# Tail of the MLP unit order, and the early load of the next quarter's input tiles (order, buffers, scratch, load points)

A Trainium2 kernel in raw Bass, reviewed for correctness before it was run.

## The reference

~~~python
import math
import jax, jax.numpy as jnp
from jax import lax
import numpy as np
D_MODEL = 1024
BATCH = 1
SEQ = 2048
DEPTH = 1
DEC_BATCH = 8
DEC_SEQ = 8
PAST_LEN = 16384
PAGE_SIZE = 128
MIX_W = D_MODEL
N_HEADS_ATT = 8
N_KV_HEADS = 2
HEAD_DIM_ATT = 64
GQA_GROUP = N_HEADS_ATT // N_KV_HEADS
ATT_W = N_HEADS_ATT * HEAD_DIM_ATT
WINDOW = 128
ATT_BLOCK = WINDOW
NUM_BUCKETS = 32
MAX_DISTANCE = 128
N_HEADS_MLSTM = 4
DV_MLSTM = (MIX_W - ATT_W) // N_HEADS_MLSTM
DK_MLSTM = DV_MLSTM // 2
MLSTM_W = N_HEADS_MLSTM * DV_MLSTM
MLSTM_CHUNK = 64
D_FF = 4 * D_MODEL
EPS = 1e-6
SPLIT_SIZES = (ATT_W, N_KV_HEADS * HEAD_DIM_ATT, N_KV_HEADS * HEAD_DIM_ATT,
               N_HEADS_MLSTM * DK_MLSTM, N_HEADS_MLSTM * DK_MLSTM, MLSTM_W, MLSTM_W,
               2 * N_HEADS_MLSTM)
IN_COLS = sum(SPLIT_SIZES)
kernel_name = 'hymba_swa_sink_mlstm_decode_step'
def rmsnorm(x, g):
    xf = x.astype(jnp.float32)
    y = xf * lax.rsqrt(jnp.mean(xf * xf, axis=-1, keepdims=True) + EPS)
    return (y * g.astype(jnp.float32)).astype(x.dtype)
def t5_bucket(dist):
    max_exact = NUM_BUCKETS // 2
    d = jnp.maximum(dist, 0)
    ratio = jnp.maximum(d, 1).astype(jnp.float32) / max_exact
    large = max_exact + (jnp.log(ratio) / math.log(MAX_DISTANCE / max_exact)
                         * (NUM_BUCKETS - max_exact)).astype(jnp.int32)
    large = jnp.minimum(large, NUM_BUCKETS - 1)
    return jnp.where(d < max_exact, d, large)
def in_projection(x, g_norm, w_in, b_gates):
    h = rmsnorm(x, g_norm)
    z = jnp.einsum('btd,dc->btc', h, w_in)
    idx = list(np.cumsum(SPLIT_SIZES)[:-1])
    qa, ka, va, qm, km, vm, om, gates = jnp.split(z, idx, axis=-1)
    B, T = x.shape[:2]
    qa = qa.reshape(B, T, N_KV_HEADS, GQA_GROUP, HEAD_DIM_ATT)
    ka = ka.reshape(B, T, N_KV_HEADS, HEAD_DIM_ATT)
    va = va.reshape(B, T, N_KV_HEADS, HEAD_DIM_ATT)
    qm = qm.reshape(B, T, N_HEADS_MLSTM, DK_MLSTM)
    km = km.reshape(B, T, N_HEADS_MLSTM, DK_MLSTM) * (DK_MLSTM ** -0.5)
    vm = vm.reshape(B, T, N_HEADS_MLSTM, DV_MLSTM)
    om = jax.nn.sigmoid(om.reshape(B, T, N_HEADS_MLSTM, DV_MLSTM))
    g = gates.astype(jnp.float32) + b_gates.astype(jnp.float32)
    ig = g[..., :N_HEADS_MLSTM]
    lf = jax.nn.log_sigmoid(g[..., N_HEADS_MLSTM:])
    return qa, ka, va, qm, km, vm, om, ig, lf
def attend_sinks(q, k, v, dist, valid, sinks, rel_bias):
    tq, tk = dist.shape
    s = jnp.einsum('...qhgd,...khd->...hgqk', q, k).astype(jnp.float32) * (HEAD_DIM_ATT ** -0.5)
    bias = rel_bias[t5_bucket(dist)].astype(jnp.float32)
    bias = bias.transpose(2, 0, 1).reshape(N_KV_HEADS, GQA_GROUP, tq, tk)
    s = jnp.where(valid, s + bias, -jnp.inf)
    sink = sinks.astype(jnp.float32).reshape(N_KV_HEADS, GQA_GROUP, 1, 1)
    m = jnp.maximum(s.max(axis=-1, keepdims=True), sink)
    p = jnp.exp(s - m)
    p = p / (p.sum(axis=-1, keepdims=True) + jnp.exp(sink - m))
    return jnp.einsum('...hgqk,...khd->...qhgd', p.astype(v.dtype), v)
def swa_prompt(qa, ka, va, sinks, rel_bias):
    B, S = qa.shape[:2]
    nb = S // ATT_BLOCK
    qb = qa.reshape(B, nb, ATT_BLOCK, N_KV_HEADS, GQA_GROUP, HEAD_DIM_ATT)
    def band(a):
        ab = a.reshape(B, nb, ATT_BLOCK, N_KV_HEADS, HEAD_DIM_ATT)
        prev = jnp.concatenate([jnp.zeros_like(ab[:, :1]), ab[:, :-1]], axis=1)
        return jnp.concatenate([prev, ab], axis=2)
    kk, vv = band(ka), band(va)
    qi = jnp.arange(ATT_BLOCK)[:, None]
    kj = jnp.arange(2 * ATT_BLOCK)[None, :]
    dist = qi + ATT_BLOCK - kj
    in_win = (dist >= 0) & (dist <= WINDOW)
    has_prev = (jnp.arange(nb)[:, None, None] > 0) | (kj >= ATT_BLOCK)[None]
    valid = (in_win[None] & has_prev)[None, :, None, None]
    o = attend_sinks(qb, kk, vv, dist, valid, sinks, rel_bias)
    return o.reshape(B, S, ATT_W)
def swa_sample(qa, ka, va, ck, cv, sinks, rel_bias):
    B, T = qa.shape[:2]
    W = ck.shape[1]
    kk = jnp.concatenate([ck.astype(ka.dtype), ka], axis=1)
    vv = jnp.concatenate([cv.astype(va.dtype), va], axis=1)
    dist = (W + jnp.arange(T))[:, None] - jnp.arange(W + T)[None, :]
    valid = (dist >= 0) & (dist <= WINDOW)
    o = attend_sinks(qa, kk, vv, dist, valid, sinks, rel_bias)
    return o.reshape(B, T, ATT_W), kk[:, -W:], vv[:, -W:]
def mlstm_chunk(carry, inp):
    C, n, m = carry
    q, k, v, ig, lf = inp
    L = q.shape[-2]
    tri = jnp.tril(jnp.ones((L, L), dtype=bool))
    b = jnp.cumsum(lf, axis=-1)
    logD = jnp.where(tri, b[..., :, None] - b[..., None, :] + ig[..., None, :], -jnp.inf)
    m_t = jnp.maximum(b + m[..., None], logD.max(axis=-1))
    D = jnp.exp(logD - m_t[..., None])
    inter = jnp.exp(b + m[..., None] - m_t)
    S = jnp.einsum('bhtd,bhsd->bhts', q, k) * D
    num = inter[..., None] * jnp.einsum('bhtd,bhde->bhte', q, C) + jnp.einsum('bhts,bhse->bhte', S, v)
    den = inter * jnp.einsum('bhtd,bhd->bht', q, n) + S.sum(axis=-1)
    h = num / jnp.maximum(jnp.abs(den), jnp.exp(-m_t))[..., None]
    m_new = m_t[..., -1]
    w = jnp.exp(b[..., -1:] - b + ig - m_new[..., None])
    decay = jnp.exp(b[..., -1] + m - m_new)
    C_new = decay[..., None, None] * C + jnp.einsum('bhs,bhsd,bhse->bhde', w, k, v)
    n_new = decay[..., None] * n + jnp.einsum('bhs,bhsd->bhd', w, k)
    return (C_new, n_new, m_new), h
def mlstm_sequence(q, k, v, ig, lf, C0, n0, m0):
    B, T = q.shape[:2]
    L = math.gcd(T, MLSTM_CHUNK)
    nc = T // L
    def to_chunks(a):
        a = a.astype(jnp.float32).reshape((B, nc, L, N_HEADS_MLSTM) + a.shape[3:])
        return jnp.moveaxis(a, (1, 3), (0, 2))
    xs = (to_chunks(q), to_chunks(k), to_chunks(v), to_chunks(ig), to_chunks(lf))
    carry0 = (C0.astype(jnp.float32), n0.astype(jnp.float32), m0.astype(jnp.float32))
    carry, h = lax.scan(mlstm_chunk, carry0, xs)
    h = jnp.moveaxis(h, (0, 2), (1, 3)).reshape(B, T, N_HEADS_MLSTM, DV_MLSTM)
    return h, carry
def merge_heads(att, h_m, o_m, g_att, g_m, w_out):
    B, T = att.shape[:2]
    a = rmsnorm(att, g_att)
    hm = o_m.astype(jnp.float32) * h_m
    hm = rmsnorm(hm, g_m.reshape(N_HEADS_MLSTM, DV_MLSTM)).reshape(B, T, MLSTM_W).astype(a.dtype)
    mix = jnp.concatenate([a, hm], axis=-1)
    return jnp.einsum('btc,cd->btd', mix, w_out)
def channel_mlp(x, g, w_up, w_down):
    h = rmsnorm(x, g)
    u = jnp.maximum(jnp.einsum('btd,df->btf', h, w_up), 0)
    return jnp.einsum('btf,fd->btd', u * u, w_down)
def setup_inputs(seed: int = 0) -> dict:
    key = jax.random.key(seed)
    ks = jax.random.split(key, 24)
    f32 = jnp.float32
    nrm = lambda k, shape, scale: scale * jax.random.normal(k, shape, f32)
    win_cache = min(WINDOW, PAST_LEN)
    return {
        'x_prompt': nrm(ks[0], (BATCH, SEQ, D_MODEL), 1.0),
        'x_sample': nrm(ks[1], (DEC_BATCH, DEC_SEQ, D_MODEL), 1.0),
        'cache_k_win': nrm(ks[2], (DEPTH, DEC_BATCH, win_cache, N_KV_HEADS, HEAD_DIM_ATT), 1.0),
        'cache_v_win': nrm(ks[3], (DEPTH, DEC_BATCH, win_cache, N_KV_HEADS, HEAD_DIM_ATT), 1.0),
        'state_C': nrm(ks[4], (DEPTH, DEC_BATCH, N_HEADS_MLSTM, DK_MLSTM, DV_MLSTM), 0.3),
        'state_n': nrm(ks[5], (DEPTH, DEC_BATCH, N_HEADS_MLSTM, DK_MLSTM), 0.3),
        'state_m': 1.0 + nrm(ks[6], (DEPTH, DEC_BATCH, N_HEADS_MLSTM), 0.5),
        'rel_bias': nrm(ks[7], (NUM_BUCKETS, N_HEADS_ATT), 0.5),
        'norm_mix': 1.0 + nrm(ks[8], (DEPTH, D_MODEL), 0.02),
        'w_in': nrm(ks[9], (DEPTH, D_MODEL, IN_COLS), D_MODEL ** -0.5),
        'b_gates': jnp.concatenate([nrm(ks[10], (DEPTH, N_HEADS_MLSTM), 0.1),
                                    3.0 + nrm(ks[11], (DEPTH, N_HEADS_MLSTM), 0.1)], axis=-1),
        'attn_sinks': nrm(ks[12], (DEPTH, N_HEADS_ATT), 0.5),
        'norm_attn_out': 1.0 + nrm(ks[13], (DEPTH, ATT_W), 0.02),
        'norm_mlstm_out': 1.0 + nrm(ks[14], (DEPTH, MLSTM_W), 0.02),
        'w_out': nrm(ks[15], (DEPTH, MIX_W, D_MODEL), MIX_W ** -0.5),
        'norm_mlp': 1.0 + nrm(ks[16], (DEPTH, D_MODEL), 0.02),
        'w_up': nrm(ks[17], (DEPTH, D_MODEL, D_FF), D_MODEL ** -0.5),
        'w_down': nrm(ks[18], (DEPTH, D_FF, D_MODEL), D_FF ** -0.5),
        'norm_final': 1.0 + nrm(ks[19], (D_MODEL,), 0.02),
    }
def reference(x_prompt, x_sample, cache_k_win, cache_v_win, state_C, state_n, state_m,
              rel_bias, norm_mix, w_in, b_gates, attn_sinks, norm_attn_out, norm_mlstm_out,
              w_out, norm_mlp, w_up, w_down, norm_final):
    yp, ys = x_prompt, x_sample
    Bp, S = yp.shape[:2]
    win_p = min(WINDOW, S)
    kwp, vwp, Cp_l, np_l, mp_l = [], [], [], [], []
    kws, vws, Cs_l, ns_l, ms_l = [], [], [], [], []
    for l in range(DEPTH):
        qa, ka, va, qm, km, vm, om, ig, lf = in_projection(yp, norm_mix[l], w_in[l], b_gates[l])
        att = swa_prompt(qa, ka, va, attn_sinks[l], rel_bias)
        C0 = jnp.zeros((Bp, N_HEADS_MLSTM, DK_MLSTM, DV_MLSTM), jnp.float32)
        n0 = jnp.zeros((Bp, N_HEADS_MLSTM, DK_MLSTM), jnp.float32)
        m0 = jnp.zeros((Bp, N_HEADS_MLSTM), jnp.float32)
        hm, (Cp, npv, mp) = mlstm_sequence(qm, km, vm, ig, lf, C0, n0, m0)
        yp = yp + merge_heads(att, hm, om, norm_attn_out[l], norm_mlstm_out[l], w_out[l])
        yp = yp + channel_mlp(yp, norm_mlp[l], w_up[l], w_down[l])
        kwp.append(ka[:, -win_p:])
        vwp.append(va[:, -win_p:])
        Cp_l.append(Cp)
        np_l.append(npv)
        mp_l.append(mp)
        qa, ka, va, qm, km, vm, om, ig, lf = in_projection(ys, norm_mix[l], w_in[l], b_gates[l])
        att, kw_new, vw_new = swa_sample(qa, ka, va, cache_k_win[l], cache_v_win[l], attn_sinks[l], rel_bias)
        hm, (Cs, nsv, msv) = mlstm_sequence(qm, km, vm, ig, lf, state_C[l], state_n[l], state_m[l])
        ys = ys + merge_heads(att, hm, om, norm_attn_out[l], norm_mlstm_out[l], w_out[l])
        ys = ys + channel_mlp(ys, norm_mlp[l], w_up[l], w_down[l])
        kws.append(kw_new)
        vws.append(vw_new)
        Cs_l.append(Cs)
        ns_l.append(nsv)
        ms_l.append(msv)
    y_prompt = rmsnorm(yp, norm_final)
    y_sample = rmsnorm(ys, norm_final)
    return (y_prompt, y_sample,
            jnp.stack(kwp), jnp.stack(vwp), jnp.stack(Cp_l), jnp.stack(np_l), jnp.stack(mp_l),
            jnp.stack(kws), jnp.stack(vws), jnp.stack(Cs_l), jnp.stack(ns_l), jnp.stack(ms_l))
_drawn_inputs = setup_inputs
def setup_inputs(seed=0):
    import zlib
    import numpy as np
    out = dict(_drawn_inputs(seed))
    spreads = {}
    factors = {'attn_sinks': 8.0,
     'norm_attn_out': 5.334,
     'norm_mlstm_out': 5.588,
     'norm_mlp': 3.784,
     'norm_final': 2.839}
    for name, (base, spread) in spreads.items():
        noise = np.random.default_rng([zlib.crc32(name.encode()), seed]).standard_normal(out[name].shape)
        drawn = base * np.exp(spread * noise) if base else spread * noise
        out[name] = __import__('jax').numpy.asarray(drawn.astype(out[name].dtype))
    for name, factor in factors.items():
        out[name] = (out[name] * factor).astype(out[name].dtype)
    return out
~~~

## The kernel before

This version passed the check below.

Parts that the change does not touch are left out, as marked.

~~~python
import math
from contextlib import ExitStack
import concourse.bass as bass
from concourse import mybir
F32 = mybir.dt.float32
F32R = mybir.dt.float32r
I32 = mybir.dt.int32
ALU = mybir.AluOpType
ACT = mybir.ActivationFunctionType
AX_X = mybir.AxisListType.X
P = 128
D = 1024
KT = D // P
SEQ = 2048
DECB, DECT = 8, 8
NS = DECB * DECT
H, KVH, DH = 8, 2, 64
GQ = H // KVH
WIN = 128
HM, DK, DV = 4, 64, 128
FF = 4 * D
NBUCKET = 32
EPS = 1e-6
LEAST = -3e38
MASKED = -1e30
C_QA, C_KA, C_VA, C_QM, C_KM, C_VM = 0, 512, 640, 768, 1024, 1280
C_GATES = 2304
NQ = 4
TQ = SEQ // NQ
BLK = TQ // P
TMAX = TQ + NS
QI, QM = NQ - 2, NQ - 1
FM_TILES = [(0, 1), (2, 3), (4,), (5, 6), (7,), (8,)]
FM_COLS = [C_QA, C_QA + 256, C_KA, C_QM, C_KM, C_KM + P]
N_FM = 9
TMW = 290
N_TM = 4
AHEAD = P + 2 * HM
FC = 512
NC = FF // FC
U_F, U_T, U_O, U_M = 0, 6, 10, 14
UNITS = U_M + 4 * NC
PIECES = 2 * UNITS
RAW = 3
UNIT_BUFS = 2
WMAX = KT * TMW
FORM = 512
T_ALL = 6424
T_SECOND = 4376
RING = 9
N_PLAIN = 2
def unit_of(u):
    if u < U_T:
        return "F", u, P * len(FM_TILES[u])
    if u < U_O:
        return "T", u - U_T, TMW
    if u < U_M:
        return "O", u - U_O, 512
    return "M", u - U_M, 256
def dmas_of(u):
    return 3 if u == U_T else 1
MLP_ORDER = [("U", 0, 0), ("U", 0, 1)]
for _c in range(1, NC):
    MLP_ORDER += [(kind, _c - (kind == "D"), half) for half in range(2) for kind in "UD"]
MLP_ORDER += [("D", NC - 1, 0), ("D", NC - 1, 1)]
def mlp_unit(u):
    return MLP_ORDER[u - U_M]
def seven(u):
    if not U_M <= u < UNITS:
        return None
    kind, c, half = mlp_unit(u)
    return 2 * c + half - N_PLAIN if kind == "U" and 2 * c + half >= N_PLAIN else None
N_SEVEN = sum(seven(u) is not None for u in range(UNITS))
FORMS_OF = "A11 A12 S1 S2 S4 S3 A22".split()
def plain_before(u):
    return 2 * sum(seven(v) is None for v in range(u))
PLAIN = plain_before(UNITS)
def ring_at(u):
    return sum(4 if seven(v) is None else 7 for v in range(U_M, u))
RING_USER = [(u, f) for u in range(U_M, UNITS) for f in range(4 if seven(u) is None else 7)]
def raw_of(q, p):
    return (q * PIECES + p) % RAW
LANDED, _n = [], [0] * RAW
for _p in range(NQ * PIECES):
    _n[_p % RAW] += dmas_of(_p % PIECES // 2)
    LANDED.append(_n[_p % RAW])
S_IN = 16 * (1 + 16 + 32 + H)
PER_VEC, PER_ACT = 79, 2
SX_SSQ, SX_ROOT = 1, 2
WARM = 36
ACT_LAST = 2
SX_NORMED, SX_GAINED, SX_SPLIT = 6, 6, 10
# ... lines 93 to 115 left out
def op_end(NT, i):
    return max(o for o, (unit, _) in enumerate(op_order(NT)) if unit == i) + 1
def u_before(NN, c):
    return N_PLAIN * 2 * NN + 2 * (2 * c - N_PLAIN) if c else 0
def up_order(u, NN):
# ... lines 121 to 123 left out
STATE_BANKS = (2, 3, 6, 7)
def hymba_layer(nc, x_prompt, x_sample, cache_k_win, cache_v_win, state_C, state_n, state_m, rel_bias,
# ... lines 126 to 130 left out
    with ctx:
        def sb(name, shape, dt=F32, where=ctx):
            return where.enter_context(nc.sbuf_tensor(name, shape, dt))
        def other(name, shape, dt):
            with nc.sbuf_tensor(name, shape, dt) as t:
# ... lines 136 to 159 left out
        PT = sb("PT", [P, 4, 4 * P])
# ... lines 161 to 173 left out
        DT = sb("DT", [P, HM, P], where=phase)
        ST = sb("ST", [P, HM, P], where=phase)
# ... lines 176 to 222 left out
        ps = [ctx.enter_context(nc.psum_tensor(f"ps{b}", [P, 512], F32)) for b in range(8)]
        bias_line = nc.dram_tensor("bias_line", [H, 3 * P], F32, kind="Internal").ap()
        bias_dram = nc.dram_tensor("bias_rows", [H, P, 3 * P], F32, kind="Internal").ap()
        def signal(name, per, first=0, extra=0):
            return Signal(ctx.enter_context(nc.semaphore(name)), per, first, extra)
# ... lines 228 to 303 left out
        def y_tile(j):
            if j % 4 < 2:
                return xn_tile(j)
            return PT[:, 2 * (j % 2):2 * (j % 2) + 2, :].rearrange("p a b -> p (a b)")
        def xn_tile(j):
            return wide[:, 4 * (j % 2):4 * (j % 2) + 4, :].rearrange("p a b -> p (a b)")
        def y_tile_last(j):
# ... lines 311 to 329 left out
        def mlp_walk(step):
            for u in range(U_M, UNITS):
                step(u, *mlp_unit(u))
        def piece_view(q, u, k):
            return raw[raw_of(q, 2 * u + k)][:, 0:4 * 256].rearrange("p (a b) -> p a b", b=256)
        def form_src(q, u, name):
            if name[0] == "S":
                return PT[:, int(name[1]) - 1, :].rearrange("p (a b) -> p a b", b=P)
            phi, kappa = int(name[1]) - 1, int(name[2]) - 1
            return piece_view(q, u, kappa)[:, :, phi * P:(phi + 1) * P]
# ... lines 340 to 347 left out
        def ring_free(eng, q, u, f):
            NT, NN = len(tokens_of(q == QM)[1]), len(tokens_of(q == QM)[2])
# ... lines 350 to 355 left out
            if seven(v) is not None:
                eng.wait_ge(m_done.sem, m_done.at(q, 7 * seven(v) + g + 1))
            elif kind == "U":
                eng.wait_ge(up_out.sem, up_out.at(q, 2 * NN * (half + 1)))
# ... lines 360 to 372 left out
        HT = TQ // 2
        def staging(last):
            T, ws = (TMAX, HT + NS) if last else (TQ, HT)
            line = flat(wide)
            c_at = [line[:, i * T:(i + 1) * T] for i in range(2)]
            at = 2 * T + ws
            s1, r6, h5, s5 = (line[:, a:b] for a, b in ((2 * T, at), (at, at + HT), (at + HT, at + 2 * HT), (at + 2 * HT, at + 2 * HT + NS)))
            return ws, c_at, s1, r6, h5, s5
        def x_flat(last):
            w = TMAX + NS if last else TMAX
            starts = (4 * w, 8 * w + (2 * TQ if last else 4 * TMAX))
            return [x_all[:, at:at + 4 * v].rearrange("p (k t) -> p k t", k=4) for at, v in zip(starts, (w, TMAX))]
        def t_forms(last):
            def part(at, w):
                return t_all[:, at:at + 4 * w].rearrange("p (k t) -> p k t", k=4)
            w = HT + NS if last else HT
            second = 8 * w if last else T_SECOND
            t2_lo = part(16 * w, HT) if last else x1_forms[:, BLK, :].rearrange("p (k t) -> p k t", k=4)
            return {"T1": (part(0, w), part(4 * w, w)), "T4": (part(second, w), part(second + 4 * w, w)),
                    "T2": (kk_forms[:, :, P:P + TQ].rearrange("p r (a t) -> p r a t", a=2), t2_lo),
                    "T3": (a_hi[:, 0:4, 0:HT], a_lo[:, 0:4, 0:HT])}
        def t_src(last, name):
            one, two = x_flat(last)
            end = TMAX if last else TQ
            return {"T1": one[:, :, HT:end], "T3": one[:, :, 0:HT], "T2": two[:, :, 0:HT], "T4": two[:, :, HT:end]}[name]
        def product_bank(at, n):
            return ps[(7 * at + n + 2) % 4]
        def ahead_tile(j):
            return PT[:, 2 * j:2 * j + 2, :].rearrange("p a b -> p (a b)") if j < 2 else xn_tile(j)
        def spare():
            return t_plain[:, 0:D]
        def turned_bank(q, n):
            return n % 4
        def first_bank(n):
            return 2 + n % 5
        def first_part(k):
            return slice(k % 2 * 2 * P, (k % 2 + 1) * 2 * P)
        def score_at(h):
            return 2 * (h % 2) + h // GQ, (h // 2) % 2 * 2 * P
        def turned_at(b):
            return b // 2 + 2 * (b % 2)
        def o_plan(last):
            return [(1, 1), (1, 1), (1, 2), (1, 1)] if last else [(1, 1)] * (BLK - 1) + [(1, 0)]
        def root_count(last, j):
            return 2 + j + 1
        def ahead(j):
            return P, j % 2, slice(j * P, (j + 1) * P)
        def ahead_stats(b, k):
            return st[:, 224 + 4 * k + 2 * b:226 + 4 * k + 2 * b]
        def sx_stat(k):
            return st[0:NS, 148 + k:149 + k]
        def last_read(half, n):
            return 2 * (BLK + 1) * (NC - 1) + half * (BLK + 1) + n
        def sink_share(j):
            return st[:, 72 + 8 * (j % 2):80 + 8 * (j % 2)]
        def values_at(g):
# ... lines 429 to 437 left out
        def tmp_tile(n):
            return PT[:, n % 2, :]
        @block.sync
        def _(sp):
# ... lines 442 to 500 left out
        def _(pool):
# ... lines 502 to 529 left out
            for q in range(QM):
# ... lines 531 to 535 left out
                if q < QI:
                    pool.wait_ge(m_done.sem, m_done.at(q, 7 * N_SEVEN))
                    bias_again()
            pool.wait_ge(split.sem, split.at(QI, 2 * BLK))
            pool.wait_ge(h_sq.sem, h_sq.at(QI, BLK))
            pool.memset(s_bias, MASKED).then_inc(s_bias0.sem, 1)
            with nc.allow_non_contiguous_dma("n, and short rows of the bias"):
# ... lines 543 to 547 left out
                for g in range(KVH):
                    for half in range(2):
                        for b4 in range(4):
# ... lines 551 to 556 left out
                            pool.dma_start(s_bias[rs, 2 * g + half, c:c + DECT], src).then_inc(s_in.sem, 16)
                pool.wait_ge(m_done.sem, m_done.at(QI, 7 * N_SEVEN))
                bias_again()
                pool.dma_start(x1[0:NS, BLK, :], x_sample.rearrange("b t d -> (b t) d")).then_inc(x_in[BLK].sem, 16)
                pool.wait_ge(dn_out.sem, dn_out.at(QI, 2 * BLK * (NC - 1)))
                pool.dma_start(ck, cache_k_win[0].rearrange("b w g d -> w b (g d)")).then_inc(s_ck.sem, 16)
                pool.wait_ge(dn_out.sem, dn_out.at(QM, 0))
# ... lines 564 to 601 left out
        def _(eng):
            def unit_used(eng, q, last, u):
                kind, n, w = unit_of(u)
                T, tiles, splits = tokens_of(q == (QI if kind in ("F", "T") else QM))
                NT, NN = len(tiles), len(splits)
# ... lines 607 to 616 left out
            def split_act(eng, q, last, u, k):
# ... lines 618 to 627 left out
                if k == 0:
                    if u == 0 and q:
                        unit_used(eng, q - 1, last, UNITS - 2)
                    elif u == 1:
                        eng.wait_ge(dn_out.sem, dn_out.at(q, 0))
# ... lines 633 to 659 left out
            def square_tile(q, NT, k):
                n = norm_order(NT)[k]
                R = NS if n == BLK else P
                eng.wait_ge(op_read.sem, op_read.at(q, op_order(NT).index((3, n)) + 1))
                eng.wait_ge(ssq.sem, ssq.at(q, k))
                eng.activation(PT[0:R, 2:4, :].rearrange("p a b -> p (a b)"), x1[0:R, n, :], ACT.Square, accum_out=st[0:R, n:n + 1]).then_inc(ssq.sem, 1)
                eng.wait_ge(ssq.sem, ssq.at(q, k + 1))
                eng.activation(st[0:R, 16 + n:17 + n], st[0:R, n:n + 1], ACT.Sqrt, bias=eps_col[0:R, :], scale=1.0 / D).then_inc(guess.sem, 1)
            def high_tile(q, NT, k):
                n = norm_order(NT)[k]
                R = NS if n == BLK else P
# ... lines 671 to 677 left out
            def final_squares(q):
                for j in range(BLK):
                    eng.wait_ge(dn_read.sem, dn_read.at(q, 2 * NC * BLK))
                    eng.wait_ge(ssq.sem, ssq.at(q, BLK + j))
                    eng.activation(PT[:, 2:4, :].rearrange("p a b -> p (a b)"), x1[:, j, :], ACT.Square, accum_out=st[:, j:j + 1]).then_inc(ssq.sem, 1)
                eng.wait_ge(var.sem, var.at(q, 4))
                eng.activation(st[:, 16:16 + BLK], st[:, 8:8 + BLK], ACT.Sqrt).then_inc(guess.sem, 1)
            def half_square(q, j):
                R = NS if j == BLK else P
                eng.wait_ge(dn_read.sem, dn_read.at(q, last_read(0, j + 1)))
                eng.wait_ge(ssq.sem, ssq.at(q, BLK + 1 + j))
                eng.activation(spare()[0:R, 0:512], x1[0:R, j, 0:512], ACT.Square, accum_out=st[0:R, j:j + 1]).then_inc(ssq.sem, 1)
            def final_square(q, n):
                j, R = down_tiles(True, UNITS - 1)[n]
                eng.wait_ge(dn_read.sem, dn_read.at(q, last_read(1, n + 1)))
                eng.wait_ge(ssq.sem, ssq.at(q, 2 * (BLK + 1) + n))
                eng.activation(spare()[0:R, 0:512], x1[0:R, j, 512:D], ACT.Square, accum_out=st[0:R, 32 + j:33 + j]).then_inc(ssq.sem, 1)
                eng.wait_ge(ssq.sem, ssq.at(q, 2 * (BLK + 1) + n + 1))
                eng.wait_ge(normed.sem, normed.at(q, BLK + 2))
                eng.activation(st[0:R, 16 + j:17 + j], st[0:R, 32 + j:33 + j], ACT.Sqrt, bias=st[0:R, 40 + j:41 + j], scale=1.0 / D).then_inc(guess.sem, 1)
            def final_scale(q, n):
                j, R = down_tiles(True, UNITS - 1)[n]
                eng.wait_ge(normed.sem, normed.at(q, BLK + 2 + n + 1))
                eng.activation(y_tile_last(j)[0:R, 0:512], y_tile_last(j)[0:R, 0:512], ACT.Copy, scale=st[0:R, 132 + j:133 + j]).then_inc(act.sem, 1)
            def store_y(q, j, src):
                R = NS if j == BLK else P
                dst = y_sample.rearrange("b t d -> (b t) d") if j == BLK else y_prompt[0, bass.ds(q * TQ + j * P, P), :]
                eng.wait_ge(y_made.sem, y_made.at(q, j + 1))
                eng.dma_start(dst, src[0:R, :]).then_inc(y_out[j % 2].sem, 16)
            def load_ahead(q, j):
                _, slot, _ = ahead(j)
                if j < 2:
                    eng.wait_ge(f_split.sem, f_split.at(q - 1, 7 * N_SEVEN))
                else:
                    eng.wait_ge(u_split.sem, u_split.at(q - 1, u_before(1, NC)))
                eng.dma_start(ahead_tile(j), x_prompt[0, bass.ds(q * TQ + j * P, P), :]).then_inc(nx_in[slot].sem, 16)
            def stats_ahead(q, b):
                eng.wait_ge(m_done.sem, m_done.at(q, 0))
                for j in (2 * b, 2 * b + 1):
                    _, slot, _ = ahead(j)
                    eng.wait_ge(nx_in[slot].sem, nx_in[slot].at(q, 16 * (j // 2 + 1)))
                    eng.wait_ge(nx_ssq.sem, nx_ssq.at(q, j))
                    eng.activation(spare(), ahead_tile(j), ACT.Square, accum_out=st[:, 224 + j:225 + j]).then_inc(nx_ssq.sem, 1)
                eng.wait_ge(nx_var.sem, nx_var.at(q, b + 1))
                eng.activation(ahead_stats(b, 2), ahead_stats(b, 1), ACT.Sqrt).then_inc(nx_root.sem, 1)
            def first_square(j):
                eng.wait_ge(x_in[j].sem, x_in[j].at(0, 16))
                eng.wait_ge(nx_ssq.sem, nx_ssq.at(0, j))
                eng.activation(PT[:, 2:4, :].rearrange("p a b -> p (a b)"), x1[:, j, :], ACT.Square, accum_out=st[:, 224 + j:225 + j]).then_inc(nx_ssq.sem, 1)
            def first_root(b):
                eng.wait_ge(nx_var.sem, nx_var.at(0, b + 1))
                eng.activation(ahead_stats(b, 2), ahead_stats(b, 1), ACT.Sqrt).then_inc(nx_root.sem, 1)
            def first_high(b, m):
                eng.wait_ge(nx_turned.sem, nx_turned.at(0, 4 * b + m + 1))
                for k in (2 * m, 2 * m + 1):
                    ins = eng.activation(a_hi[:, k, 2 * b * P:2 * (b + 1) * P], ps[first_bank(4 * b + m)][:, first_part(k)], ACT.Copy, scale=gains[:, 0, k:k + 1])
                ins.then_inc(nx_high.sem, 1)
            def sample_stats():
                eng.wait_ge(x_in[BLK].sem, x_in[BLK].at(0, 16))
                eng.wait_ge(nx_ssq.sem, nx_ssq.at(0, BLK))
                eng.activation(PT[0:NS, 2:4, :].rearrange("p a b -> p (a b)"), x1[0:NS, BLK, :], ACT.Square, accum_out=sx_stat(0)).then_inc(sx_act.sem, 1)
                eng.wait_ge(sx_vec.sem, sx_vec.at(0, 1))
                eng.activation(sx_stat(2), sx_stat(1), ACT.Sqrt).then_inc(sx_act.sem, 1)
            def sample_high():
                for m in range(2):
                    eng.wait_ge(sx_vec.sem, sx_vec.at(0, SX_GAINED + m + 1))
                    eng.activation(a_hi[:, 4 * m:4 * m + 4, zs], tmp_tile(m)[:, 0:4 * NS].rearrange("p (k t) -> p k t", k=4), ACT.Copy)
                    eng.activation(a_lo[:, 4 * m:4 * m + 4, sample_again], tmp_tile(m)[:, 0:4 * NS].rearrange("p (k t) -> p k t", k=4), ACT.Copy).then_inc(sx_act.sem, 1)
            def high_ahead(q, b):
                for j in (2 * b, 2 * b + 1):
# ... lines 748 to 754 left out
            def square_values(q, j):
                eng.wait_ge(on_ok.sem, on_ok.at(q, j + 1))
                eng.activation(osq[:, :], ogain[:, :], ACT.Square, accum_out=st[:, 100 + j:101 + j]).then_inc(on_sq.sem, 1)
            def squares(q, j):
                eng.wait_ge(h_ok.sem, h_ok.at(q, j + 1))
                if j:
                    eng.wait_ge(h_sq.sem, h_sq.at(q, j))
                for h in range(HM):
                    ins = eng.activation(osq[:, h * DV:(h + 1) * DV], om[:, j, h * DV:(h + 1) * DV], ACT.Square, accum_out=st[:, 160 + HM * j + h:161 + HM * j + h])
                ins.then_inc(h_sq.sem, 1)
            def quarter(q, last):
                T, tiles, splits = tokens_of(last)
                u_hi, u_lo = u_views(last)
                NT, NN = len(tiles), len(splits)
                _, in_tiles, in_splits = tokens_of(q == QI)
                NTI, NNI = len(in_tiles), len(in_splits)
# ... lines 771 to 780 left out
                for u in range(U_T):
# ... lines 782 to 786 left out
                    for f in FM_TILES[u]:
                        for off, w in in_splits:
                            o += 1
                            eng.wait_ge(fm_out.sem, fm_out.at(q, o))
                            dst = kk[:, 0, P + off:P + off + w] if f == 4 else zT[:, f - (f > 4), off:off + w]
                            scale = 0.125 if f < 4 or f > 6 else 1.0
                            eng.activation(dst, ps[(o - 1) % banks][:, 0:w], ACT.Copy, scale=scale).then_inc(fm_read.sem, 1)
# ... lines 794 to 799 left out
                    if 4 in FM_TILES[u]:
                        for g in range(2):
                            eng.wait_ge(fm_read.sem, fm_read.at(q, 5 * NNI))
                            eng.dma_start(kk[g * DH:(g + 1) * DH, 1, P:P + TQ], kk[(1 - g) * DH:(2 - g) * DH, 0, P:P + TQ]).then_inc(swapped.sem, 16)
                def tm_split(o, n):
                    for m in range(o, o + n):
# ... lines 806 to 822 left out
                for j in range(BLK):
# ... lines 824 to 837 left out
                    for b in (2, 3):
                        eng.wait_ge(pt_out.sem, pt_out.at(q, 4 * j + b + 1))
                        eng.activation(PT[:, b, :], ps[turned_at(b)][:, :], ACT.Copy).then_inc(pt_act.sem, 1)
                    tm_split(o, 3)
                    o += 3
# ... lines 843 to 900 left out
                if not last:
                    eng.activation(kk[:, :, 0:P], kk[:, :, TQ:TQ + P], ACT.Copy).then_inc(carried.sem, 1)
                    eng.activation(vv[:, 0, :, :], vv[:, BLK, :, :], ACT.Copy).then_inc(carried.sem, 1)
                square_tile(q, NT, 1)
# ... lines 905 to 934 left out
                def take_copy(u):
                    at = seven(u)
                    eng.wait_ge(m_done.sem, m_done.at(q, 7 * at + 1))
                    eng.activation(s1, product_bank(at, 0)[:, 0:ws], ACT.Copy).then_inc(cp_ok.sem, 1)
                def room_for(c):
# ... lines 940 to 943 left out
                def square_up(u, phi):
# ... lines 945 to 948 left out
                    eng.wait_ge(u_rel.sem, u_rel.at(q, 2 * at + phi + 1))
                    eng.activation(c_at[phi], c_at[phi], ACT.Square).then_inc(u_sq.sem, 1)
                    n = 2 * NN * N_PLAIN + 2 * at + phi + 1
                    eng.wait_ge(u_sq.sem, u_sq.at(q, n))
                    room_for(c)
                    eng.activation(u_hi[c % 2][:, half * 2 + phi, 0:T], c_at[phi], ACT.Copy).then_inc(u_high.sem, 1)
                def plain_up(u):
                    kind, c, half = mlp_unit(u)
                    for n, (t, s) in enumerate(up_order(u, NN)):
# ... lines 958 to 960 left out
                        if n == 0 and half:
                            eng.wait_ge(u_split.sem, u_split.at(q, 2 * NN))
                        elif n == 0 and last:
                            eng.wait_ge(turned.sem, turned.at(q, 2 * NT))
                        mine = c_at[t][:, off:off + w]
                        eng.activation(mine, ps[(o + 2) % 4][:, 0:w], ACT.Relu).then_inc(up_read.sem, 1)
                        eng.wait_ge(up_read.sem, up_read.at(q, o + 1))
                        eng.activation(mine, mine, ACT.Square).then_inc(u_sq.sem, 1)
                        eng.wait_ge(u_sq.sem, u_sq.at(q, o + 1))
                        eng.activation(u_hi[0][:, half * 2 + t, off:off + w], mine, ACT.Copy).then_inc(u_high.sem, 1)
                def step(u, kind, c, half):
                    end = last and u == UNITS - 1
                    nq, nu = (q, u + 1) if u + 1 < UNITS else (q + 1, 0)
                    before = u - 1 if u > U_M and seven(u - 1) is not None else None
                    def next_part(n):
                        if end:
                            return
                        if seven(nu) is None:
                            if n % 2 == 0:
                                split_act(eng, nq, last, nu, n // 2)
                            return
                        for f in ((0, 1), (2,), (3, 4), (5, 6))[n]:
                            high_form(nq, nu, f)
                    if seven(u) is not None:
                        if seven(u) == 0:
                            t_high_part("T3")
                        if before is not None:
                            square_up(before, 1)
                        take_copy(u)
                        next_part(0)
                        next_part(1)
                        next_part(2)
                        next_part(3)
                        square_up(u, 0)
                    elif kind == "U":
                        next_part(0)
                        if half:
                            next_part(1)
                            plain_up(u)
                            next_part(2)
                            next_part(3)
                        else:
                            next_part(2)
                            t_high_part("T1")
                            t_high_part("T2")
                            plain_up(u)
                            t_high_part("T4")
                    else:
                        if before is not None:
                            square_up(before, 1)
                        for n in range(4):
                            next_part(n)
                    if u == UNITS - 5 and not last:
                        load_ahead(q + 1, 0)
                        load_ahead(q + 1, 1)
                    if u == UNITS - 4 and not last:
                        stats_ahead(q + 1, 0)
                    if u == UNITS - 3 and not last:
                        high_ahead(q + 1, 0)
                        load_ahead(q + 1, 2)
                        load_ahead(q + 1, 3)
                    if u == UNITS - 2 and not last:
                        stats_ahead(q + 1, 1)
                    if u == UNITS - 1 and not last:
                        high_ahead(q + 1, 1)
                mlp_walk(step)
                if not last:
                    split_act(eng, q + 1, False, 1, 0)
                    split_act(eng, q + 1, False, 1, 1)
                    final_squares(q)
                else:
                    eng.wait_ge(m_done.sem, m_done.at(q, 7 * N_SEVEN))
                    for j in range(BLK + 1):
                        half_square(q, j)
                    assert act.n == ACT_LAST, act.n
                    for n in range(BLK + 1):
                        final_square(q, n)
                        if n:
                            final_scale(q, n - 1)
                    final_scale(q, BLK)
            SAMPLE_AFTER_TILE = {0: "keys", 2: "weights", 3: "turned", 5: "squares", 6: "values", 7: "mix", 8: "root"}
            SAMPLE_AFTER_SPLIT = {1: "columns"}
            SAMPLE_LAST = "heads"
            def sample_act(step):
                if step == "keys":
                    eng.wait_ge(s_kout.sem, s_kout.at(0, 1))
                    for b in range(2):
                        ins = eng.activation(ckT[:, 4 * b:4 * b + 4, :].rearrange("p b c -> p (b c)"), ps[2 + b][:, :], ACT.Copy)
# ... lines 1049 to 1060 left out
                elif step == "weights":
# ... lines 1062 to 1067 left out
                    for n in range(4):
                        exp(s_p[:, n, :], s_p[:, n, :], bias=st[:, 64 + n:65 + n], accum_out=st[:, 72 + n:73 + n]).then_inc(s_sum.sem, 1)
                    eng.wait_ge(s_esa.sem, s_esa.at(0, 1))
                    exp(st[:, 80:84], st[:, 80:84]).then_inc(s_esok.sem, 1)
# ... lines 1072 to 1076 left out
                elif step == "squares":
                    eng.wait_ge(s_h.sem, s_h.at(0, 1))
                    eng.activation(og[0:NS, :, :], hm[0:NS, :, :], ACT.Square).then_inc(s_hsq.sem, 1)
                elif step == "values":
                    eng.wait_ge(s_os.sem, s_os.at(0, 1))
                    eng.wait_ge(s_on.sem, s_on.at(0, 16 * 2))
                    eng.activation(osq[:, 0:4 * NS], osn.rearrange("p i t -> p (i t)"), ACT.Square).then_inc(s_osq.sem, 1)
                elif step == "mix":
                    eng.wait_ge(s_mix_vec.sem, s_mix_vec.at(0, 1))
# ... lines 1086 to 1095 left out
            for k in range(2):
                w = unit_of(0)[2]
                src = w_in[0, k * 512:(k + 1) * 512, FM_COLS[0]:FM_COLS[0] + w].rearrange("(a p) n -> p a n", p=P)
                eng.dma_start(raw[raw_of(0, k)][:, 0:4 * w].rearrange("p (a b) -> p a b", b=w), src).then_inc(w_landed[raw_of(0, k)].sem, 16)
            give_first(eng, ssq, up_read, cp_ok, pt_act, carried, nx_ssq, nx_root, nx_high, *y_out)
            eng.wait_ge(setup.sem, setup.at(0, 1))
            eng.activation(st[:, 147:148], st[:, 147:148], ACT.Sqrt)
# ... lines 1103 to 1123 left out
        def _(eng):
# ... lines 1125 to 1197 left out
            def scale_tile(q, n, sq, root):
                R = NS if n == BLK else P
# ... lines 1200 to 1212 left out
            def norm_tile(q, NT, k):
                n = norm_order(NT)[k]
                R = NS if n == BLK else P
                scale_tile(q, n, k + 1, root_count(NT > BLK, k))
                if k >= 2:
                    eng.wait_ge(turned.sem, turned.at(q, 2 * (k - 1)))
                eng.tensor_scalar(xn_tile(k)[0:R, :], x1[0:R, n, :], st[0:R, 132 + n:133 + n], None, ALU.mult).then_inc(normed.sem, 1)
            def take_tile(q, NT, k):
                n = norm_order(NT)[k]
                R = NS if n == BLK else P
# ... lines 1223 to 1226 left out
            def low_tile(q, NT, k):
                n = norm_order(NT)[k]
                R = NS if n == BLK else P
# ... lines 1230 to 1242 left out
            def final_half(q, j):
                R = NS if j == BLK else P
# ... lines 1245 to 1326 left out
            SAMPLE_AFTER_SPLIT = {0: ("normaliser",), 1: ("scores",), 2: ("turned",), 3: ("heads", "state0"), 4: ("state1", "mix"), 5: ("scales",)}
# ... lines 1328 to 1459 left out
            def mean_ahead(q, b):
                eng.wait_ge(nx_ssq.sem, nx_ssq.at(q, 2 * b + 2))
                eng.tensor_scalar(ahead_stats(b, 1), ahead_stats(b, 0), 1.0 / D, EPS, ALU.mult, ALU.add).then_inc(nx_var.sem, 1)
            def root_ahead(q, b):
# ... lines 1464 to 1472 left out
            def scale_ahead(q, b):
# ... lines 1474 to 1477 left out
                for n, j in enumerate((2 * b, 2 * b + 1)):
                    eng.tensor_scalar(ahead_tile(j), ahead_tile(j), y[:, n:n + 1], None, ALU.mult).then_inc(nx_normed.sem, 1)
            def first_scale(b):
                y = ahead_stats(b, 2)
# ... lines 1482 to 1484 left out
                for n, j in enumerate((2 * b, 2 * b + 1)):
                    eng.tensor_scalar(xn_tile(n), x1[:, j, :], y[:, n:n + 1], None, ALU.mult).then_inc(nx_normed.sem, 1)
            def first_take(b, m):
                cs = slice(2 * b * P, 2 * (b + 1) * P)
# ... lines 1489 to 1500 left out
            def sample_scale():
# ... lines 1502 to 1513 left out
                eng.wait_ge(nx_turned.sem, nx_turned.at(0, 2 * BLK))
                eng.tensor_scalar(xn_tile(0)[0:NS, :], x1[0:NS, BLK, :], y, None, ALU.mult).then_inc(sx_vec.sem, 1)
            def sample_take():
                for m in range(2):
# ... lines 1518 to 1562 left out
            def take_turned(q, j):
                for b in range(2):
                    eng.wait_ge(pt_out.sem, pt_out.at(q, 4 * j + b + 1))
                    if j and b == 0:
                        eng.wait_ge(o_out.sem, o_out.at(q, 2 * j))
                    eng.tensor_copy(PT[:, b, :], ps[turned_at(b)][:, :]).then_inc(pt_vec.sem, 1)
            def take_values(q, j):
                eng.wait_ge(on_out.sem, on_out.at(q, j + 1))
# ... lines 1571 to 1619 left out
            def quarter(q, last):
                T, tiles, splits = tokens_of(last)
                u_hi, u_lo = u_views(last)
                NT, NN = len(tiles), len(splits)
                _, in_tiles, _ = tokens_of(q == QI)
                NTI = len(in_tiles)
# ... lines 1626 to 1883 left out
                def take_sum(u, n):
                    at = seven(u)
                    m2, m5, m6, m3, m7, m4 = (product_bank(at, i + 1) for i in range(6))
                    if n == 0:
                        eng.wait_ge(m_done.sem, m_done.at(q, 7 * at + 2))
                        eng.wait_ge(cp_ok.sem, cp_ok.at(q, at + 1))
                        eng.wait_ge(u_split.sem, u_split.at(q, 2 * NN * N_PLAIN + max(2 * at - 1, 0)))
                        ins = tt(c_at[0][:, HT:HT + ws], m2[:, 0:ws], s1, ALU.add)
                    elif n == 1:
                        eng.wait_ge(m_done.sem, m_done.at(q, 7 * at + 4))
                        ins = tt(r6, m6[:, 0:HT], s1[:, 0:HT], ALU.add)
                    elif n == 2:
# ... lines 1896 to 1899 left out
                    elif n == 3:
                        eng.wait_ge(m_done.sem, m_done.at(q, 7 * at + 5))
                        eng.wait_ge(c_add.sem, c_add.at(q, 7 * at + 3))
                        ins = tt(c_at[0][:, 0:HT], m3[:, 0:HT], h5, ALU.add)
                    elif n == 4:
                        eng.wait_ge(m_done.sem, m_done.at(q, 7 * at + 6))
                        if at:
                            eng.wait_ge(u_split.sem, u_split.at(q, 2 * NN * N_PLAIN + 2 * at))
                        ins = tt(c_at[1][:, HT:TQ], m7[:, 0:HT], r6, ALU.add)
                    elif n == 5:
                        ins = tt(c_at[1][:, 0:HT], m7[:, 0:HT], h5, ALU.add)
                    else:
                        eng.wait_ge(m_done.sem, m_done.at(q, 7 * at + 7))
                        if last:
                            tt(c_at[1][:, TQ:TMAX], m4[:, HT:ws], s5, ALU.add)
# ... lines 1915 to 1917 left out
                def low_up(u, t, off, w, n):
# ... lines 1919 to 1925 left out
                    if off + w > TQ:
                        ins = tt(hi[:, TMAX:TMAX + NS], mine[:, TQ:TMAX], hi[:, TQ:TMAX].bitcast(F32), ALU.subtract)
                    ins.then_inc(u_split.sem, 1)
                def low_sum(u, phi):
                    low_up(u, phi, 0, T, 2 * NN * N_PLAIN + 2 * seven(u) + phi + 1)
# ... lines 1931 to 2061 left out
        def _(eng):
# ... lines 2063 to 2091 left out
            def turn(q, NT, k):
                n = norm_order(NT)[k]
                R = NS if n == BLK else P
# ... lines 2095 to 2253 left out
            def sample_pe(o):
# ... lines 2255 to 2288 left out
                elif o == 2:
                    eng.wait_ge(s_ccols.sem, s_ccols.at(0, 3))
                    for i in range(2):
                        eng.transpose(ps[6][0:NS, P + i * P:P + (i + 1) * P], zT[:, 6 + i, zs], ident[:, :])
                    eng.transpose(ps[6][0:NS, 3 * P:4 * P], kk[:, 0, P + TQ:P + TMAX], ident[:, :]).then_inc(s_k2.sem, 1)
                elif o in (3, 4):
                    i = o - 3
# ... lines 2296 to 2356 left out
            def quarter(q, last):
                T, tiles, splits = tokens_of(last)
                u_hi, u_lo = u_views(last)
                NT, NN = len(tiles), len(splits)
                _, in_tiles, in_splits = tokens_of(q == QI)
                NTI, NNI = len(in_tiles), len(in_splits)
# ... lines 2363 to 2491 left out
                if last:
                    eng.wait_ge(c_ok.sem, c_ok.at(q, BLK))
                    eng.transpose(ps[6][:, 0:P], kk[:, 0, TQ:TQ + P], ident[:, :]).then_inc(kwin_ps.sem, 1)
                    op_at(3, BLK)
                    eng.wait_ge(kwin_vec.sem, kwin_vec.at(0, 1))
# ... lines 2497 to 2531 left out
                def product(u, f, w, right):
# ... lines 2533 to 2535 left out
                    for k in range(4):
# ... lines 2537 to 2539 left out
                        ins = eng.matmul(out, lo[:, k, :], rh, start=False, stop=(k == 3))
                    ins.then_inc(m_done.sem, 1)
                def seven_products(u):
                    at = seven(u)
# ... lines 2544 to 2572 left out
                def step(u, kind, c, half):
# ... lines 2574 to 2591 left out
                    else:
                        b = c % 2
                        eng.wait_ge(u_split.sem, u_split.at(q, u_before(NN, c + 1)))
                        for n, (j, R) in enumerate(down_tiles(last, u)):
                            o = 2 * NT * c + half * NT + n
# ... lines 2597 to 2613 left out
_INS = ['x_prompt', 'x_sample', 'cache_k_win', 'cache_v_win', 'state_C', 'state_n', 'state_m', 'rel_bias',
        'norm_mix', 'w_in', 'b_gates', 'attn_sinks', 'norm_attn_out', 'norm_mlstm_out', 'w_out', 'norm_mlp',
        'w_up', 'w_down', 'norm_final']
_OUTS = [(1, SEQ, D), (DECB, DECT, D), (1, 1, WIN, KVH, DH), (1, 1, WIN, KVH, DH), (1, 1, HM, DK, DV),
# ... lines 2618 to 2648 left out
def kernel(**inputs):
# ... lines 2650 to 2655 left out
    for name, a in [(n, inputs[n]) for n in _INS] + list(constants().items()):
        a = _np.ascontiguousarray(a)
        arrays[f"in_{name}_dram"] = a
        args.append(nc.dram_tensor(f"in_{name}_dram", a.shape, _mybir.dt.from_np(a.dtype), kind="ExternalInput").ap())
    for i, shape in enumerate(_OUTS):
        args.append(nc.dram_tensor(f"out_{i}_dram", shape, F32, kind="ExternalOutput").ap())
# ... lines 2662 to 2665 left out
~~~

## The change

The last two up-projection units are now run back to back before the final four down-projection units, so the last seven-product unit of a quarter finishes earlier. That frees the T1 form columns of `t_plain` and lets all four tiles of the next quarter's `x_prompt` be fetched together inside the last up unit, well ahead of their use. Tiles 2 and 3 move from `wide` to `t_plain`. The scratch output of the squares moves to `kk[:, :, P:P + TQ]`, which is idle once the T2 products are done.

~~~diff
--- before.py
+++ after.py
@@ -59,11 +59,11 @@
     return "M", u - U_M, 256
 def dmas_of(u):
     return 3 if u == U_T else 1
 MLP_ORDER = [("U", 0, 0), ("U", 0, 1)]
-for _c in range(1, NC):
+for _c in range(1, NC - 1):
     MLP_ORDER += [(kind, _c - (kind == "D"), half) for half in range(2) for kind in "UD"]
-MLP_ORDER += [("D", NC - 1, 0), ("D", NC - 1, 1)]
+MLP_ORDER += [(kind, c, half) for kind, c in (("U", NC - 1), ("D", NC - 2), ("D", NC - 1)) for half in range(2)]
 def mlp_unit(u):
     return MLP_ORDER[u - U_M]
 def seven(u):
     if not U_M <= u < UNITS:
@@ -397,9 +397,9 @@
             return {"T1": one[:, :, HT:end], "T3": one[:, :, 0:HT], "T2": two[:, :, 0:HT], "T4": two[:, :, HT:end]}[name]
         def product_bank(at, n):
             return ps[(7 * at + n + 2) % 4]
         def ahead_tile(j):
-            return PT[:, 2 * j:2 * j + 2, :].rearrange("p a b -> p (a b)") if j < 2 else xn_tile(j)
+            return PT[:, 2 * j:2 * j + 2, :].rearrange("p a b -> p (a b)") if j < 2 else t_plain[:, (j - 2) * D:(j - 1) * D]
         def spare():
             return t_plain[:, 0:D]
         def turned_bank(q, n):
             return n % 4
@@ -708,17 +708,17 @@
                 _, slot, _ = ahead(j)
                 if j < 2:
                     eng.wait_ge(f_split.sem, f_split.at(q - 1, 7 * N_SEVEN))
                 else:
-                    eng.wait_ge(u_split.sem, u_split.at(q - 1, u_before(1, NC)))
+                    eng.wait_ge(m_done.sem, m_done.at(q - 1, 7 * N_SEVEN - 4))
                 eng.dma_start(ahead_tile(j), x_prompt[0, bass.ds(q * TQ + j * P, P), :]).then_inc(nx_in[slot].sem, 16)
             def stats_ahead(q, b):
                 eng.wait_ge(m_done.sem, m_done.at(q, 0))
                 for j in (2 * b, 2 * b + 1):
                     _, slot, _ = ahead(j)
                     eng.wait_ge(nx_in[slot].sem, nx_in[slot].at(q, 16 * (j // 2 + 1)))
                     eng.wait_ge(nx_ssq.sem, nx_ssq.at(q, j))
-                    eng.activation(spare(), ahead_tile(j), ACT.Square, accum_out=st[:, 224 + j:225 + j]).then_inc(nx_ssq.sem, 1)
+                    eng.activation(kk[:, :, P:P + TQ], ahead_tile(j).rearrange("p (r t) -> p r t", r=2), ACT.Square, accum_out=st[:, 224 + j:225 + j]).then_inc(nx_ssq.sem, 1)
                 eng.wait_ge(nx_var.sem, nx_var.at(q, b + 1))
                 eng.activation(ahead_stats(b, 2), ahead_stats(b, 1), ACT.Sqrt).then_inc(nx_root.sem, 1)
             def first_square(j):
                 eng.wait_ge(x_in[j].sem, x_in[j].at(0, 16))
@@ -988,8 +988,11 @@
                             square_up(before, 1)
                         take_copy(u)
                         next_part(0)
                         next_part(1)
+                        if u == UNITS - 5 and not last:
+                            for j in range(BLK):
+                                load_ahead(q + 1, j)
                         next_part(2)
                         next_part(3)
                         square_up(u, 0)
                     elif kind == "U":
@@ -1009,17 +1012,12 @@
                         if before is not None:
                             square_up(before, 1)
                         for n in range(4):
                             next_part(n)
-                    if u == UNITS - 5 and not last:
-                        load_ahead(q + 1, 0)
-                        load_ahead(q + 1, 1)
                     if u == UNITS - 4 and not last:
                         stats_ahead(q + 1, 0)
                     if u == UNITS - 3 and not last:
                         high_ahead(q + 1, 0)
-                        load_ahead(q + 1, 2)
-                        load_ahead(q + 1, 3)
                     if u == UNITS - 2 and not last:
                         stats_ahead(q + 1, 1)
                     if u == UNITS - 1 and not last:
                         high_ahead(q + 1, 1)
~~~

## The check

The check is the build for the chip, then a run in the instruction-level simulator with its race detector on. The run must end, and the outputs must be finite and agree with the reference within bounds. The ways it can end:

A. it passes
B. a data race: two accesses to the same memory (SBUF, PSUM or DRAM) that nothing orders, a PSUM bank conflict among them
C. a semaphore race: a wait that different increments can meet, or an increment or clear that is not ordered with a wait and can change what the wait sees
D. deadlock or hang: instructions wait on each other for ever, whether the build finds the cycle, the simulator stops, or the run times out
E. NaN or inf turns up in an output or on the way
F. wrong values: finite, but they differ from the reference by more than the check allows
G. a read of memory that was never written or still holds another tile's data, or an access out of bounds
H. the build refuses the kernel: no space, an operand or instruction that the hardware rules do not allow, or a check of the builder such as low-precision accumulation
I. the chip stops the program with an error

## The review, before the run

**New order.** With NC = 8, U_M = 14 and UNITS = 46, the old tail was U70 D60 U71 D61 D70 D71 at units 40 to 45. The new tail is U70 U71 D60 D61 D70 D71. There are still 32 entries, and the sequence within the U units and within the D units is unchanged. Values such as `7 * seven(v) + g + 1`, `u_before(NN, c + 1)` and `2 * NT * c + half * NT + n` therefore keep their meaning.

**Two adjacent seven-product units.** The ACT branch for sevens already holds `if before is not None: square_up(before, 1)`. The ring has 9 slots. In step U70, forms 0 and 1 of U71 replace D51 forms, and forms 2 to 6 replace U70 forms 0 to 4. The last of these needs U70's fifth product, whose bank is the one freed by `take_copy(U70)`, and ACT issues that earlier. No cycle appears. `s1` is safe if products wait for their PSUM banks, because U71's first product then follows the sums of U70 that read `s1`. The Vector and PE `step` bodies are hidden, so a small deadlock risk remains.

**`room_for(7)`.** U7 reuses chunk 5's buffers, and D50 and D51 still precede U70.

**Load waits in step U71.** `f_split.at(q - 1, 7 * N_SEVEN)` is met by form work of step U70, which needs nothing ACT does later. `7 * N_SEVEN - 4` means three products of the last unit are done, the third being S1·T1. With w = 256, T1 hi and lo fill columns 0 to 2047, exactly `t_plain[:, 0:2 * D]` if `t_plain` aliases `t_all` from column 0. PT is free once all forms are split.

**Scratch in `kk`.** `kk[:, :, P:P + TQ]` is [128, 2, 512], and the rearranged tile has the same shape. T2 hi lived there, and `m_done.at(q, 0)` for the next quarter means all products are done. The carry in columns 0 to P and the sample columns from P + TQ are not touched. The later key write on ACT follows the wait on `nx_var`, which Vector raises after both squares.

**`bias_again`.** It starts after all products and may reload memory under the T forms. The old scratch shows that columns 0 to 1023 are not the bias, because both would have been written unordered. Columns 1024 to 2047 are new territory and their owner is hidden. T4 at 4376 to 6423 is also 2048 wide and is the likelier overlap. This leaves some chance of a data race.

**`nx_in`: the place of least trust.** `_, slot, _ = ahead(j)` gives slot `j % 2`, so tiles 0 and 2 share `nx_in[0]`, and tiles 1 and 3 share `nx_in[1]`. Each load adds 16. The reader waits for `nx_in[slot].at(q, 16 * (j // 2 + 1))`, which is 16 for tile 0 and 32 for tile 2.

The old code issued loads 0 and 1 after unit 41. `stats_ahead(q + 1, 0)` after unit 42 waited for both, and loads 2 and 3 were issued after unit 43. Each semaphore had one DMA in flight.

The new code runs `for j in range(BLK): load_ahead(q + 1, j)` in one go. Between loads 0 and 2 ACT waits only for PE's `m_done`, which says nothing about load 0. Both DMAs are then in flight on `nx_in[0]`. The value 16 can be made of, for example, 10 increments from tile 0 and 6 from tile 2.

The Trainium skill's DMA page says that engines finish independently, that completion is not FIFO per issuing engine, and that each in-flight slot needs its own semaphore. The wait for 16 in `stats_ahead` therefore does not prove that tile 0 landed, and tile 1 has the same fault. The values would usually be right in a run, but the race detector is on and nothing orders tile 2's increment after the wait for 16. Elsewhere the kernel has, for example, one semaphore per tile (`x_in[j]`) or a wait for a full total (`s_on.at(0, 16 * 2)`), and no visible line shows such an intermediate wait being accepted with both loads in flight.

**Numerics.** The arithmetic is unchanged.

Chances: A 0.17, B 0.12, C 0.62, D 0.04, E 0.01, F 0.02, G 0.01, H 0.01, I 0.00

Forecast: C

## The result

The version failed with a semaphore race.

~~~text
SemaphoreRace: Activation (I-2072) waits for semaphore $127 nx_in0 >= 16, which can be met by Activation (I-2040) (incremented it to 16) and also by Activation (I-2044) (incremented it to 32): on hardware the wait may pass after either.
~~~

## The repair

A later version passed the same check. Against the failing version:

~~~diff
--- before.py
+++ after.py
@@ -699,29 +699,27 @@
                 j, R = down_tiles(True, UNITS - 1)[n]
                 eng.wait_ge(normed.sem, normed.at(q, BLK + 2 + n + 1))
                 eng.activation(y_tile_last(j)[0:R, 0:512], y_tile_last(j)[0:R, 0:512], ACT.Copy, scale=st[0:R, 132 + j:133 + j]).then_inc(act.sem, 1)
             def store_y(q, j, src):
                 R = NS if j == BLK else P
                 dst = y_sample.rearrange("b t d -> (b t) d") if j == BLK else y_prompt[0, bass.ds(q * TQ + j * P, P), :]
                 eng.wait_ge(y_made.sem, y_made.at(q, j + 1))
                 eng.dma_start(dst, src[0:R, :]).then_inc(y_out[j % 2].sem, 16)
             def load_ahead(q, j):
-                _, slot, _ = ahead(j)
                 if j < 2:
                     eng.wait_ge(f_split.sem, f_split.at(q - 1, 7 * N_SEVEN))
                 else:
                     eng.wait_ge(m_done.sem, m_done.at(q - 1, 7 * N_SEVEN - 4))
-                eng.dma_start(ahead_tile(j), x_prompt[0, bass.ds(q * TQ + j * P, P), :]).then_inc(nx_in[slot].sem, 16)
+                eng.dma_start(ahead_tile(j), x_prompt[0, bass.ds(q * TQ + j * P, P), :]).then_inc(nx_in[j // 2].sem, 16)
             def stats_ahead(q, b):
                 eng.wait_ge(m_done.sem, m_done.at(q, 0))
                 for j in (2 * b, 2 * b + 1):
-                    _, slot, _ = ahead(j)
-                    eng.wait_ge(nx_in[slot].sem, nx_in[slot].at(q, 16 * (j // 2 + 1)))
+                    eng.wait_ge(nx_in[b].sem, nx_in[b].at(q, 32))
                     eng.wait_ge(nx_ssq.sem, nx_ssq.at(q, j))
                     eng.activation(kk[:, :, P:P + TQ], ahead_tile(j).rearrange("p (r t) -> p r t", r=2), ACT.Square, accum_out=st[:, 224 + j:225 + j]).then_inc(nx_ssq.sem, 1)
                 eng.wait_ge(nx_var.sem, nx_var.at(q, b + 1))
                 eng.activation(ahead_stats(b, 2), ahead_stats(b, 1), ACT.Sqrt).then_inc(nx_root.sem, 1)
             def first_square(j):
                 eng.wait_ge(x_in[j].sem, x_in[j].at(0, 16))
                 eng.wait_ge(nx_ssq.sem, nx_ssq.at(0, j))
                 eng.activation(PT[:, 2:4, :].rearrange("p a b -> p (a b)"), x1[:, j, :], ACT.Square, accum_out=st[:, 224 + j:225 + j]).then_inc(nx_ssq.sem, 1)
             def first_root(b):
~~~

## Which parts matter

Each of these was run through the same check:

- only the part of the repair at lines 713 to 713 (from `eng.dma_start(ahead_tile(j), x_prompt[0, bass.ds(q * TQ + j * P, P), :`) of the failing version: failed with a semaphore race, as before
- only the part of the repair at lines 717 to 718 (from `_, slot, _ = ahead(j)`) of the failing version: passed the check

## Why

**The fault.** Two loads share one semaphore, and the reader waits for a value halfway to their total. `ahead(j)` returns `P, j % 2, slice(j * P, (j + 1) * P)`, so tiles 0 and 2 increment `nx_in[0]`, and tiles 1 and 3 increment `nx_in[1]`. `stats_ahead` waits for `nx_in[slot].at(q, 16 * (j // 2 + 1))`, which means 16 for tiles 0 and 1 and 32 for tiles 2 and 3.

Before the change, this sharing was safe by order. ACT issued loads 0 and 1 after unit `UNITS - 5`. It waited for 16 on each semaphore in `stats_ahead(q + 1, 0)` after unit `UNITS - 4`. It issued loads 2 and 3 only after unit `UNITS - 3`. The second increment could not exist before the wait for 16 had passed.

The change issues all four loads inside unit `UNITS - 5`, in `for j in range(BLK): load_ahead(q + 1, j)`. Load 2's own wait is now for `m_done.at(q - 1, 7 * N_SEVEN - 4)`, a count of PE products that does not depend on load 0 having landed. The wait for 16 comes one unit later, with both loads possibly in flight.

**The message.** `nx_in0` goes to 16 at I-2040 and to 32 at I-2044. The only increments of `nx_in` in the printed lines are in `load_ahead`. Each call issues one wait and one DMA, so if each wait takes a number of its own, load 0 at I-2040 puts load 1 at I-2042 and load 2 at I-2044. I-2072, which waits for 16, is then the wait for tile 0 in `stats_ahead(q + 1, 0)`. Tile 1 has the same fault on `nx_in[1]`, but the report names only one wait.

**The repair.** It pairs the tiles by batch. `nx_in[j // 2]` collects tiles 0 and 1 on one semaphore and tiles 2 and 3 on the other, and `nx_in[b].at(q, 32)` waits for the full total of both. No mixture of partial increments gives 32 before both tiles have landed, so the two halves together are a cure.

**The parts.** The increment at line 713 alone fails as before. It puts tiles 0 and 1 on `nx_in[0]`, and the old wait for 16 can be met by either one.

The waits at lines 717 to 718 alone pass the check, so they are what removes the message: no wait for 16 is left. That part alone does not pair each wait with its tiles. Increments still go by `j % 2`, so `nx_in[0] >= 32` proves tiles 0 and 2, while batch 0 reads tiles 0 and 1. No printed wait on `nx_in[1]` covers the load of tile 1 before its `ACT.Square`. This half silences the check and leaves that read resting on something else, and line 713 closes the gap.

Dropping `_, slot, _ = ahead(j)` from `load_ahead` is only tidying. The new unit order, the tiles in `t_plain` and the `kk` scratch stay in the passing version, so they needed no repair.

**Not settled.** Why the race detector accepted tile 1 in the second partial run is not shown. It may count a later load on ACT's queue as proof of an earlier one, or an order may stand in lines left out.

## On a chip

It could do harm on a chip: the Trainium skill's DMA page says that two DMAs in flight on one semaphore can fill the count between them, with stale partitions seen on trn2, so `ACT.Square` could sum bytes that have not landed. How often it would happen here is not shown; load 2 first waits for three products of the last up unit, which may give load 0 a head start. By the same page completion is not FIFO per issuing engine, though each DMA engine's semaphore write lands after that engine's earlier writes. If tiles 1 and 2 both use all 16 engines, tile 2's full count may therefore cover tile 1, but the partial repair that passed would rest on that split and not on a wait for tile 1.

## The review in hindsight

The review was right, in letter and in cause. The deciding step was to set the place of each load against the place of each wait, before and after: "Each semaphore had one DMA in flight" for the old order, and "ACT waits only for PE's `m_done`, which says nothing about load 0" for the new one. It worked out `j % 2` and the values 16 and 32 from `ahead` and `stats_ahead`, which are the values in the message. It also saw that tile 1 has the same fault.

Its other doubts, the `bias_again` overlap and the Vector and PE `step` bodies, are closed as far as the check goes. The repaired version keeps those parts of the change and passes.

## What to carry to other kernels

When loads are moved earlier or gathered into one loop, list for each semaphore which DMAs can now be in flight together, and compare that with each waited value. For a wait on part of a semaphore's DMA total, check that the next load is issued only after that wait has passed or after the counted loads are known to have landed. Give each group that is read together its own semaphore and wait for its full total, changing increment and wait as a pair. A pass of the check does not prove the pairing: here the waits alone passed while one tile had no printed wait of its own.
